# A change to a kernel

A Trainium2 kernel in raw Bass. Each change is traced through the code before it is run; then its result is given, and at the end why.

## The inputs

From the reference program:

~~~python
D_MODEL = 1024
BATCH = 1
SEQ = 128
DEPTH = 1
DEC_BATCH = 1
DEC_SEQ = 512
PAST_LEN = 128
GRID_W = 64
POOL_WIDTH = 512
POOL_GROUPS = 4
POOL_GROUP_DIM = POOL_WIDTH // POOL_GROUPS
POOL_WINDOWS = (2, 4, 8, 16)
N_RET_HEADS = 4
RET_DK = 128
RET_DV = 256
RET_QK_WIDTH = N_RET_HEADS * RET_DK
RET_V_WIDTH = N_RET_HEADS * RET_DV
IN_WIDTH = POOL_WIDTH + 2 * RET_QK_WIDTH + 2 * RET_V_WIDTH
RET_CHUNK = 128
N_BRANCHES = 2
N_EXPERTS = 16
EXPERT_FF = 2816
EC_CAPACITY_FACTOR = 2
ROPE_BASE = 10000.0
EPS = 1e-6
kernel_name = "hybrid_pool_retention_ec_moe_diffusion_step"
_drawn_inputs = setup_inputs
def setup_inputs(seed: int = 0) -> dict:
    key = jax.random.key(seed)
    ks = jax.random.split(key, 26)
    f32 = jnp.float32
    nrm = lambda k, shape, s: jax.random.normal(k, shape, f32) * s
    gamma0 = 1.0 - 2.0 ** (-5.0 - np.arange(N_RET_HEADS, dtype=np.float32))
    decay_init = jnp.asarray(np.log(-np.log(gamma0)).astype(np.float32))
    return {
        "x_prompt": nrm(ks[0], (BATCH, SEQ, D_MODEL), 1.0),
        "x_sample": nrm(ks[1], (DEC_BATCH, DEC_SEQ, D_MODEL), 1.0),
        "c": nrm(ks[2], (DEC_BATCH, D_MODEL), 1.0),
        "state_ret": nrm(ks[3], (DEC_BATCH, DEPTH, 2, N_RET_HEADS, RET_DK, RET_DV), 1.0),
        "c_ctx": nrm(ks[4], (D_MODEL,), 1.0),
        "w_ada": nrm(ks[5], (DEPTH, D_MODEL, 6 * D_MODEL), 0.5 * D_MODEL ** -0.5),
        "b_ada": nrm(ks[6], (DEPTH, 6 * D_MODEL), 0.02),
        "norm1_g": 1.0 + nrm(ks[7], (DEPTH, D_MODEL), 0.02),
        "w_in": nrm(ks[8], (DEPTH, D_MODEL, IN_WIDTH), D_MODEL ** -0.5),
        "w_pool": nrm(ks[9], (DEPTH, POOL_GROUPS, POOL_GROUP_DIM, POOL_GROUP_DIM), POOL_GROUP_DIM ** -0.5),
        "pool_scale": 1.0 + nrm(ks[10], (DEPTH, POOL_WIDTH), 0.02),
        "w_pool_out": nrm(ks[11], (DEPTH, POOL_WIDTH, D_MODEL), POOL_WIDTH ** -0.5),
        "ret_decay": decay_init[None, None, :] + nrm(ks[12], (DEPTH, 2, N_RET_HEADS), 0.05),
        "ret_gn_g": 1.0 + nrm(ks[13], (DEPTH, RET_V_WIDTH), 0.02),
        "w_ret_out": nrm(ks[14], (DEPTH, RET_V_WIDTH, D_MODEL), RET_V_WIDTH ** -0.5),
        "w_branch_gate": nrm(ks[15], (DEPTH, D_MODEL, N_BRANCHES * D_MODEL), D_MODEL ** -0.5),
        "b_branch_gate": nrm(ks[16], (DEPTH, N_BRANCHES * D_MODEL), 0.02),
        "w_out": nrm(ks[17], (DEPTH, D_MODEL, D_MODEL), D_MODEL ** -0.5),
        "norm2_g": 1.0 + nrm(ks[18], (DEPTH, D_MODEL), 0.02),
        "w_router": nrm(ks[19], (DEPTH, D_MODEL, N_EXPERTS), D_MODEL ** -0.5),
        "w_exp_gate": nrm(ks[20], (DEPTH, N_EXPERTS, D_MODEL, EXPERT_FF), D_MODEL ** -0.5),
        "w_exp_up": nrm(ks[21], (DEPTH, N_EXPERTS, D_MODEL, EXPERT_FF), D_MODEL ** -0.5),
        "w_exp_down": nrm(ks[22], (DEPTH, N_EXPERTS, EXPERT_FF, D_MODEL), EXPERT_FF ** -0.5),
        "final_norm_g": 1.0 + nrm(ks[23], (D_MODEL,), 0.02),
    }
def setup_inputs(seed=0):
    import zlib
    import numpy as np
    out = dict(_drawn_inputs(seed))
    spreads = {}
    factors = {'pool_scale': 8.0,
     'ret_gn_g': 8.0,
     'b_branch_gate': 8.0,
     'norm2_g': 8.0,
     'final_norm_g': 2.907}
    for name, (base, spread) in spreads.items():
        noise = np.random.default_rng([zlib.crc32(name.encode()), seed]).standard_normal(out[name].shape)
        drawn = base * np.exp(spread * noise) if base else spread * noise
        out[name] = __import__('jax').numpy.asarray(drawn.astype(out[name].dtype))
    for name, factor in factors.items():
        out[name] = (out[name] * factor).astype(out[name].dtype)
    return out
~~~

## The kernel

This version passes the check below. Parts that the changes do not touch are left out, as marked.

~~~python
import numpy as np
import concourse.bass as bass
from concourse import mybir
from contextlib import ExitStack
F32 = mybir.dt.float32
F32R = mybir.dt.float32r
I32 = mybir.dt.int32
U32 = mybir.dt.uint32
ALU = mybir.AluOpType
ACT = mybir.ActivationFunctionType
AX = mybir.AxisListType
P = 128
D = 1024
KT = D // P
L_S, L_P = 512, 128
NS = L_S // P
NT = NS + 1
T = L_S + L_P
HALF = T // 2
# ... lines 20 to 22 left out
DK = 128
DV = 256
NE = 16
FF = 2816
C_S, C_P = 2 * L_S // NE, 2 * L_P // NE
CAP = C_S + C_P
GRID_W = 64
EPS = 1e-6
WB = 2048
# ... lines 32 to 37 stand in the diff
CHUNKS = ((0, 512), (512, 1024), (1024, FH))
EB = 2 * FH
PER = 4
NB = 6 * PER
RAW_E = 2 * PER
SPLIT_E = 3
DOWN_AT, DOWN_N = (0, 3, 6, 9), (3, 3, 3, 2)
# ... lines 45 to 63 left out
    row, col = (tok // GRID_W).astype(np.float32), (tok % GRID_W).astype(np.float32)
# ... lines 65 to 75 left out
def trunk_blocks():
    ada = [("ada", b) for b in range(24)]
# ... lines 78 to 81 left out
BLOCKS = trunk_blocks()
INDEX = {b: n for n, b in enumerate(BLOCKS)}
QKV = BLOCKS[8:16]
BRANCH = BLOCKS[32:]
def acc_units():
    out = []
    out += [(("ada", b, 0), "act") for b in range(8)]
    for b in QKV:
        out += [(b + (lt,), "act") for lt in range(NT)]
    for h in range(H):
        out += [(("kvf", h, lt), "state") for lt in (0, 1, 2)] + [(("kvb", h, lt), "state") for lt in (3, 2, 1)]
        out += [(("kvf", h, 4), "dve"), (("kvb", h, 4), "dve")]
        for lt in range(NT + 1):
            if lt < NT:
                out.append((("sc", h, lt), "dve"))
            if lt:
                out.append((("o", h, lt - 1), "act"))
            if lt < 4:
                out.append((("ada", 8 + 4 * h + lt, 0), "act"))
# ... lines 101 to 109 stand in the diff
    return out
def tr_units():
    out = [(("vec", 0, 0), "act"), (("h", 0, 0), "h"), (("h", 0, 1), "h")]
    for b in QKV[:4]:
        for lt in range(NT):
# ... lines 115 to 120 left out
    for h in range(H):
        if h:
# ... lines 123 to 131 stand in the diff
    def __init__(self, units, banks):
        self.at = {u: i for i, (u, _) in enumerate(units)}
        self.engine = [e for _, e in units]
        self.banks = banks
        self.n = len(units)
    def bank(self, u):
        return self.banks[self.at[u] % len(self.banks)]
    def full(self, u):
        return self.at[u] + 1
    def previous(self, u):
# ... lines 142 to 146 left out
            n *= 4
        if self.engine[i] == "product":
# ... lines 149 to 154 stand in the diff
          w_router, w_exp_gate, w_exp_up, w_exp_down, final_norm_g, tables, y_prompt, y_sample, new_state):
    ctx = ExitStack()
    with ctx:
        base = 16512
        def at(name, offset, shape, dt=F32):
            return nc.alloc_sbuf_tensor_at(name, shape, dt, offset=base + offset)
        A, X, CC, RT, HT, M0 = 0, 45056, 65536, 116736, 141312, 174080
        act_hi, act_lo = at("act_hi", A, [P, KT, T], F32R), at("act_lo", A + 20480, [P, KT, T], F32R)
# ... lines 163 to 166 left out
        x2 = at("x2", X, [P, NT, D])
# ... lines 168 to 180 left out
        raw_t = at("raw_t", RT, [P, RAW_T, WB])
        wt_hi, wt_lo = at("wt_hi", HT, [P, SPLIT_T, WB], F32R), at("wt_lo", HT + 16384, [P, SPLIT_T, WB], F32R)
# ... lines 183 to 203 left out
        kpow = misc("kpow", [P, 2])
        edge = misc("edge", [P, 4, 16])
        mv = misc("mv", [P, NT, 2])
        small = misc("small", [P, 64])
        wr_sb = misc("wr_sb", [P, KT, NE])
        wp_sb = misc("wp_sb", [P, 4, P])
        dead = place[0]
# ... lines 211 to 223 left out
        rtmp = at("rtmp", dead + 6912, [P, 2, HALF])
        g1_b = at("g1_b", dead + 9472, [P, 2, D])
        gs2_b = at("gs2_b", dead + 17664, [P, 2, D])
        adar = at("adar", dead + 25856, [96, P])
        assert dead + 25856 + 512 <= 229344 - base
        raw_e = [at("raw_e0", CC, [P, PER * EB]), at("raw_e1", A, [P, PER * EB])]
# ... lines 230 to 258 stand in the diff
        ada_ps = bank[7]
        h2_dram = nc.dram_tensor("h2_scratch", (T, D), F32, kind="Internal").ap()
        acc_dram = nc.dram_tensor("acc_scratch", (T, D), F32, kind="Internal").ap()
        ada_dram = nc.dram_tensor("ada_scratch", (96, P), F32, kind="Internal").ap()
        def sem(name):
            return ctx.enter_context(nc.semaphore(name))
        s_x = [sem(f"s_x{i}") for i in range(NT)]
        s_cond, s_const, s_decay, s_s0 = sem("s_cond"), sem("s_const"), sem("s_decay"), [sem("s_s0a"), sem("s_s0b")]
        s_pow = sem("s_pow")
        w_landed = [sem(f"w_landed{i}") for i in range(RAW_T)]
        w_hi_done, w_lo_done, ada_done = sem("w_hi_done"), sem("w_lo_done"), sem("ada_done")
        acc_full = sem("acc_full")
        acc_read = {"act": sem("acc_read_act"), "dve": sem("acc_read_dve")}
        tr_full = sem("tr_full")
        tr_read = {"act": sem("tr_read_act"), "dve": sem("tr_read_dve")}
        s_scond, s_ada0, s_ada, s_gs = sem("s_scond"), sem("s_ada0"), sem("s_ada"), sem("s_gs")
        s_x2, s_fg = sem("s_x2done"), sem("s_fg")
        s_ms, s_sqrt, s_rstd, s_xn = sem("s_ms"), sem("s_sqrt"), sem("s_rstd"), sem("s_xn")
# ... lines 277 to 281 left out
        s_state, s_outst, s_stdma = sem("s_state"), sem("s_outst"), sem("s_stdma")
        s_mv, s_osq, s_on = sem("s_mv"), sem("s_osq"), sem("s_on")
        s_adar, s_adaw, s_bc = sem("s_adar"), sem("s_adaw"), sem("s_bc")
        s_gsil, s_gmul, s_ghi, s_glo = sem("s_gsil"), sem("s_gmul"), sem("s_ghi"), sem("s_glo")
        acc_read["state"], acc_read["product"] = s_state, s_gmul
        s_pool, s_pooled = sem("s_pool"), sem("s_pooled")
# ... lines 288 to 294 stand in the diff
        e_landed = [sem(f"e_landed{i}") for i in range(RAW_E)]
        e_hi, e_lo, e_used = sem("e_hi"), sem("e_lo"), sem("e_used")
        e_silu, e_hid, e_tr, e_tr_hi, e_tr_split = (sem(n) for n in ("e_silu", "e_hid", "e_tr", "e_tr_hi", "e_tr_split"))
        e_free = [sem(f"e_free{i}") for i in range(2)]
        s_hold = sem("s_hold")
        e_out, e_idx, e_gath, s_g2 = sem("e_out"), sem("e_idx"), sem("e_gath"), sem("s_g2")
        s_eps, s_fin, s_y, s_out = sem("s_eps"), [sem(f"s_fin{i}") for i in range(NT)], sem("s_y"), sem("s_out")
        block = ctx.enter_context(nc.Block())
        def x_dram(lt):
# ... lines 304 to 313 stand in the diff
        def wait_raw_free(eng, n):
            before = n - RAW_T
            if 0 <= before < WHOLE:
                eng.wait_ge(acc_full, ACC.full(("ada", before, 0)))
            elif before >= WHOLE:
                eng.wait_ge(w_lo_done, before - WHOLE + 1)
        def e_raw(n):
            return raw_e[n % RAW_E // PER][:, n % PER * EB:(n % PER + 1) * EB]
# ... lines 322 to 331 left out
        def _(sp):
# ... lines 333 to 367 left out
        def _(pool):
# ... lines 369 to 474 left out
            for cnd in range(2):
                pool.dma_start(sh2_b[cnd].rearrange("p (j q) -> p j q", j=8),
                               ada_row(3, cnd).to_broadcast([P, 8, P])).then_inc(s_sh2, 16)
            for y in range(24, 40):
                ct, f = divmod(y - 24, 2)
                pool.wait_ge(s_ghi, y + 1)
# ... lines 481 to 497 stand in the diff
            def hold():
                nc.gpsimd.tensor_tensor(small[:, 62:64], kpow[:], kpow[:], ALU.add).then_inc(s_hold, 1)
            def gather():
                pool.indirect_dma_start(x_rows[:], None, h2_dram, bass.IndirectOffsetOnAxis(idx_gather[:, 0:1], 0))\
                    .then_inc(e_gath, 16)
            def scatter():
                pool.indirect_dma_start(acc_dram, bass.IndirectOffsetOnAxis(idx_scatter[:, 0:1], 0), out_rows[:], None,
                                        compute_op=ALU.add).then_inc(s_acc, 16)
# ... lines 506 to 511 stand in the diff
                    pool.wait_ge(e_tr, NG * e + 2)
                    pool.wait_ge(s_hold, 2 * e + 1)
# ... lines 514 to 523 left out
        def qk_t(s, tr):
# ... lines 525 to 527 left out
            dst = (q_t if kind == "q" else k_t)[:, 2 * i:2 * i + 2, lt * P:(lt + 1) * P]
# ... lines 529 to 537 left out
        def _(act):
            steps = [0]
            def tick(ins):
                steps[0] += 1
                ins.then_inc(act_step, 1)
                act.wait_ge(act_step, steps[0])
            load_vectors(act, 4, 8)
            def split(m):
                if m >= len(BLOCKS):
                    return
# ... lines 548 to 555 stand in the diff
            def tr(u):
                act.wait_ge(tr_full, TR.full(u))
                return bank[TR.bank(u)]
            def decay_tables():
                act.wait_ge(s_decay, 16)
                nc.scalar.activation(lgam[:], lgam[:], ACT.Exp).then_inc(s_exp, 1)
# ... lines 562 to 652 left out
            for m in range(32, 52):
# ... lines 654 to 668 left out
                for cc in range(4 if kind == "po" else 2):
                    for f in range(2):
# ... lines 671 to 684 left out
                        elif kind in ("sr", "sp"):
# ... lines 686 to 689 left out
                            dst, b0 = (mix, 8) if kind == "sr" else (sig_p, 0)
                            nc.scalar.activation(dst[:, ct, span], src, ACT.Sigmoid, bias=bbg[:, b0 + ct:b0 + ct + 1])\
                              .then_inc(acc_read["act"], 1)
                        elif kind == "po":
                            ct = 4 * i + cc
                            z = 2 * ct + f
                            act.wait_ge(s_gmul, 24 + z + 1)
# ... lines 697 to 725 stand in the diff
                                     bank[2 + i][:, 0:4 * CAP].rearrange("p (a b) -> p a b", a=4), ACT.Copy).then_inc(e_tr_hi, 1)
            def hid_hi(e, g):
                act.wait_ge(e_tr, NG * e + 2 + g + 1)
                t0, n = FTH * (g // 2) + TILE_EDGE[g % 2], TILE_EDGE[g % 2 + 1] - TILE_EDGE[g % 2]
# ... lines 730 to 740 stand in the diff
                for n in range(NB):
                    if n in TR_AFTER:
# ... lines 743 to 745 left out
                    if n + SPLIT_E < NB:
# ... lines 747 to 749 left out
                    if n in (3, 11):
                        half = n // RAW_E
                        act.wait_ge(e_used, e * NB + n + 1 + SPLIT_E)
                        act.wait_ge(e_hid, 6 * e + 3 * half + 3)
                        for c, (c0, c1) in enumerate(CHUNKS):
                            nc.scalar.activation(silu_g[:, c0:c1], bank[c][0:CAP, 0:c1 - c0], ACT.Silu).then_inc(e_silu, 1)
# ... lines 756 to 766 stand in the diff
                nc.scalar.activation(y_sq[:, lt % 2, :], y_tile[:, lt, :], ACT.Square, accum_out=small[:, lt:lt + 1])\
                  .then_inc(act_step, 1)
# ... lines 769 to 772 left out
        def _(dve):
            steps = [0]
            def tick(ins):
                steps[0] += 1
                ins.then_inc(dve_step, 1)
                dve.wait_ge(dve_step, steps[0])
            def split(m):
                if m >= len(BLOCKS):
# ... lines 781 to 788 stand in the diff
            def tr(u):
                dve.wait_ge(tr_full, TR.full(u))
                return bank[TR.bank(u)]
            def decay_tables():
                dve.wait_ge(s_exp, 1)
                nc.vector.tensor_scalar(lgam[:], lgam[:], -1.0, None, ALU.mult).then_inc(s_lgam, 1)
# ... lines 795 to 934 left out
            for m in range(32, 52):
# ... lines 936 to 950 left out
                for cc in range(4 if kind == "po" else 2):
                    for f in range(2):
# ... lines 953 to 972 left out
                        elif kind == "po":
# ... lines 974 to 980 left out
                            nc.vector.tensor_tensor(rtmp[:, z % 2, :], src, sig_p[:, ct, span], ALU.mult)\
                              .then_inc(acc_read["dve"], 1)
                            dve.wait_ge(acc_read["dve"], DVE_READ[kind, i, cc, f])
                            nc.vector.tensor_tensor(rtmp[:, z % 2, :], rtmp[:, z % 2, :], mix[:, ct, span], ALU.add)\
                              .then_inc(s_gmul, 1)
                            z += 1
# ... lines 987 to 1056 stand in the diff
                    cur = aff_t[:, src, lo:lo + n]
                    tick(nc.vector.max(top_v[:, o], cur))
                    nc.vector.max_index(top_i[:, o], top_v[:, o], cur).then_inc(s_top, 1)
                    if r + 1 < cap // 8:
# ... lines 1061 to 1067 stand in the diff
            nc.vector.tensor_copy(idx_all[:], src[0:CAP, 0:NE]).then_inc(s_idx, 1)
            dve.wait_ge(s_idx, 1)
            nc.vector.tensor_copy(idx_gather[:], idx_all[:, 0:1]).then_inc(e_idx, 1)
            src = tr(("ga", 0, 0))
            nc.vector.tensor_copy(gate_all[:], src[0:CAP, 0:NE]).then_inc(s_idx, 1)
            dve.wait_ge(s_idx, 2)
            def x_lo(e, i):
                dve.wait_ge(e_tr_hi, NG * e + i + 1)
                nc.vector.tensor_tensor(xs_lo[:, 4 * i:4 * i + 4, :],
                                        bank[2 + i][:, 0:4 * CAP].rearrange("p (a b) -> p a b", a=4),
                                        xs_hi[:, 4 * i:4 * i + 4, :].bitcast(F32), ALU.subtract).then_inc(e_tr_split, 1)
            def hid_lo(e, g):
                dve.wait_ge(e_tr_hi, NG * e + 2 + g + 1)
                t0, n = FTH * (g // 2) + TILE_EDGE[g % 2], TILE_EDGE[g % 2 + 1] - TILE_EDGE[g % 2]
# ... lines 1082 to 1093 stand in the diff
            def expert(e, last):
                if not last:
                    dve.wait_ge(e_gath, 16 * e + 16)
                    nc.vector.tensor_copy(idx_gather[:], idx_all[:, bass.ds(e + 1, 1)]).then_inc(e_idx, 1)
                for n in range(NB):
# ... lines 1099 to 1106 left out
                    if n == 13:
                        dve.wait_ge(s_acc, 16 * NT + 16 * e)
                        col = slice(e, e + 1) if isinstance(e, int) else bass.ds(e, 1)
# ... lines 1110 to 1137 left out
        def _(pe):
            mm = nc.tensor.matmul
            def acc(u):
                before = ACC.previous(u)
                if before:
                    pe.wait_ge(acc_read[before[0]], before[1])
                return bank[ACC.bank(u)]
            def tr(u):
                before = TR.previous(u)
                if before:
                    pe.wait_ge(tr_read[before[0]], before[1])
                return bank[TR.bank(u)]
            def transpose(dst, src):
                n = src.shape[0]
                return nc.tensor.transpose(dst, src, ident[0:n, 0:n])
# ... lines 1153 to 1179 left out
            def by_tokens(b, hi, lo, after=None):
                m = INDEX[b]
                pe.wait_ge(w_lo_done, m - WHOLE + 1)
                wh = wt_hi[:, m % SPLIT_T, :].rearrange("p (k f) -> p k f", k=KT)
                wl = wt_lo[:, m % SPLIT_T, :].rearrange("p (k f) -> p k f", k=KT)
                for lt in range(NT):
                    if b == ("q", 0):
                        if lt + 1 < NT:
                            h_transpose(lt + 1)
                        pe.wait_ge(s_hlo, 2 * lt + 2)
                    o = acc(b + (lt,))[:, 0:256]
                    sl = slice(lt * P, (lt + 1) * P)
                    pairs = [pr for k in range(KT) for pr in ((hi[:, k, sl], wh[:, k, :]), (lo[:, k, sl], wh[:, k, :]),
                                                               (hi[:, k, sl], wl[:, k, :]))]
                    three(o, pairs, 3 * KT).then_inc(acc_full, 1)
                    if after:
                        after(lt)
                return m
# ... lines 1198 to 1261 left out
            for h in range(H):
# ... lines 1263 to 1270 left out
                for lt in range(NT + 1):
# ... lines 1272 to 1274 left out
                    if lt:
# ... lines 1276 to 1279 left out
                        if t < NS:
                            mm(o, qf[:, t, :], s0[:, h % 2, 0, :] if t == 0 else states[:, t - 1, :], start=False, stop=False)
                            ins = mm(o, qb[:, t, :], s0[:, h % 2, 1, :] if t == 3 else states[:, 3 + 2 - t, :],
# ... lines 1283 to 1290 left out
            for m in range(32, 52):
# ... lines 1292 to 1295 left out
                if b == ("sp", 0):
                    pe.wait_ge(s_pooled, 1)
                    pe.wait_ge(s_const, 16 * N_CONST)
                    for g in range(4):
                        for f in range(2):
                            mm(acc(("pg", g, f))[:, 0:HALF], wp_sb[:, g, :], pooled[:, g, f * HALF:(f + 1) * HALF],
                               start=True, stop=True).then_inc(acc_full, 1)
                if b == ("po", 0):
                    pe.wait_ge(s_glo, 24)
                hi, lo = {"ro": (ret_hi, ret_lo), "po": (py_hi, py_lo)}.get(kind, (act_hi, act_lo))
                by_channels(b, hi, lo, 4 if kind == "po" else KT, 512 if kind == "po" else 256)
                if b == ("g", 0):
# ... lines 1308 to 1349 stand in the diff
            def x_group(e, i):
                pe.wait_ge(e_gath, 16 * e + 16)
                for a in range(4):
                    k = 4 * i + a
                    ins = transpose(bank[2 + i][:, a * CAP:(a + 1) * CAP], x_rows[:, k * P:(k + 1) * P])
                ins.then_inc(e_tr, 1)
            def hid_group(e, g):
# ... lines 1357 to 1362 left out
                for i in range(n):
                    ins = transpose(bank[HID_BANK[g]][:, i * CAP:(i + 1) * CAP], hid[:, (t0 + i) * P:(t0 + i + 1) * P])
# ... lines 1365 to 1414 left out
HID_BANK = (6, 7, 0, 1)
TR_AFTER = {8: 0, 9: 1, 16: 2, 17: 3}
X_AFTER = {18: 0, 19: 1}
N_CONST = 6
N_VEC = 108
def _counts(units, engine):
    out, n = {}, 0
    for u, e in units:
        if e == engine:
# ... lines 1424 to 1430 stand in the diff
ACT_READ_U = [ACT_READ["u", g // 2, g % 2, 1] for g in range(4)]
ACT_READ_O = {(h, lt): ACT_READ["o", h, lt] for h in range(H) for lt in range(NT)}
ACT_READ_G = [ACT_READ["g", z // 4, z // 2 % 2, z % 2] for z in range(16)]
ACT_READ_SR = ACT_READ["sr", 3, 1, 1]
# ... lines 1435 to 1441 stand in the diff
        "w_router", "w_exp_gate", "w_exp_up", "w_exp_down", "final_norm_g"]
_OUTS = [(1, L_P, D), (1, L_S, D), (1, 1, 2, H, DK, DV)]
# ... lines 1444 to 1459 left out
~~~

## The check

Each version is built for the chip and then run in the instruction-level simulator with its race detector on. The run must end, and the outputs must be finite and agree with the reference within bounds. A version can fail by a data race, a semaphore race, a deadlock, NaN or inf, wrong values, a read of memory that it has not written, or a refusal by the build. The simulator fills memory that was never written with NaN and refuses most reads of bytes that still belong to an earlier tile. The race detector takes semaphore waits and drains, with what follows from them, as order. Queue order serves between TensorE's matmuls and transposes, except in the row-tile case below; on another engine it does not order a compute instruction's write after an earlier compute instruction's read, whatever the distance. It also counts as data races, when nothing orders them, two engines on one PSUM bank and 32-partition quadrant, reads included; two matmuls from different row tiles of one tiling mode into one bank and quadrant; and two Pool instructions in which different Q7 cores both read or both write the same 16 partitions, the cores being counted from each operand's start partition. A wait on an engine's compute instruction covers its earlier compute instructions. Most reads of SBUF or PSUM bytes last written under another tensor's name are refused, padding included.

## Change 1, to the kernel above

~~~diff
--- before.py
+++ after.py
@@ -32,6 +32,7 @@
 RAW_T = 3
 SPLIT_T = 2
 WHOLE = 8
+ORDER = (4, 0, 1, 2, 3)
 FT = FF // P
 FTH = FT // 2
 FH = FF // 2
@@ -101,9 +102,7 @@
     for b in BRANCH:
         if b == ("sp", 0):
             out += [(("pg", g, f), "product") for g in range(4) for f in range(2)]
-        if b[0] == "wo":
-            out += [(b + (lt,), "dve") for lt in range(NT)]
-        else:
+        if b[0] != "wo":
             engine = "act" if b[0] in ("g", "u", "sr", "sp") else "dve"
             n = 4 if b[0] == "po" else 2
             out += [(b + (c, f), engine) for c in range(n) for f in range(2)]
@@ -123,9 +122,11 @@
             out += [(("on", h - 1, lt), "act") for lt in range(NT)]
     out += [(("ada", 0, 0), "act")]
     out += [(("on", H - 1, lt), "act") for lt in range(NT)]
-    for lt in range(NT):
+    for lt in ORDER:
         out += [(("h2", lt, 0), "act"), (("h2", lt, 1), "act")]
-    out += [(("af", 0, 0), "act"), (("af", 1, 0), "act")]
+        if lt == ORDER[2]:
+            out += [(("af", 1, 0), "act")]
+    out += [(("af", 0, 0), "act")]
     out += [(("ix", 0, 0), "dve"), (("ga", 0, 0), "dve")]
     return out
 class Plan:
@@ -149,6 +150,10 @@
             n += 16
         return self.engine[i], n
 ACC = Plan(acc_units(), (0, 1, 2, 3, 4))
+LAST_IN = {ACC.banks[i % 5]: i for i in range(ACC.n - 5, ACC.n)}
+OLDEST = sorted(LAST_IN, key=lambda b: LAST_IN[b])
+WO_BANKS = ((7, OLDEST[0]), (OLDEST[1], OLDEST[2]), (OLDEST[3], OLDEST[4]))
+LG_BANK = {lt: OLDEST[4] if lt == NS else OLDEST[3] for lt in range(NT)}
 TR = Plan(tr_units(), (5, 6))
 def build(nc, x_prompt, x_sample, c, state_ret, c_ctx, w_ada, b_ada, norm1_g, w_in, w_pool, pool_scale,
           w_pool_out, ret_decay, ret_gn_g, w_ret_out, w_branch_gate, b_branch_gate, w_out, norm2_g,
@@ -230,29 +235,31 @@
         SP0 = CC + 45056
         we_hi = [at(f"we_hi{i}", SP0 + o, [P, EB], F32R) for i, o in enumerate((0, 22528, 45056))]
         we_lo = [at(f"we_lo{i}", o, [P, EB], F32R) for i, o in enumerate((SP0 + 11264, SP0 + 33792, X))]
-        h2 = at("h2", SP0 + 22528, [P, 3, D])
-        x2_sq = at("x2_sq", SP0 + 11264, [P, D])
-        h2_t = at("h2_t", HT + 8192, [P, 2, D])
+        wo_hi = [wt_hi[:, 0, :], wt_hi[:, 1, :], at("wo_hi2", CC, [P, WB], F32R)[:], at("wo_hi3", CC + 40960, [P, WB], F32R)[:]]
+        wo_lo = [wt_lo[:, 0, :], wt_lo[:, 1, :], at("wo_lo2", CC + 8192, [P, WB], F32R)[:],
+                 at("wo_lo3", CC + 24576, [P, WB], F32R)[:]]
+        r_tmp = [at("r_tmp0", CC + 49152, [P, 512]), at("r_tmp1", dead + 4096, [P, 512])]
+        x2_sq = at("x2_sq", RT, [P, D])
+        h2_t = at("h2_t", RT + 8192, [P, 2, D])
+        h2 = at("h2", RT + 16384, [P, 2, D])
         sh2_b = [at("sh2_sample", dead + 26400, [P, D]), at("sh2_prompt", dead, [P, D])]
-        lg_t = at("lg_t", HT + 16384, [NE, T])
-        aff = at("aff", HT + 18944, [P, NT, NE])
-        aff_t = at("aff_t", HT + 19264, [NE, 2, T])
-        top_v = at("top_v", HT + 24384, [NE, CAP])
-        top_i = at("top_i", HT + 24704, [NE, CAP], U32)
-        top_f = at("top_f", HT + 25024, [NE, CAP])
-        assert HT + 25344 <= SP0 + 56320 and SP0 + 56320 == HT + 25600
+        aff_t = at("aff_t", dead + 4096, [NE, 2, T])
+        aff = at("aff", dead + 30496, [P, NT, NE])
+        top_v = at("top_v", dead + 30816, [NE, CAP])
+        top_i = at("top_i", dead + 31136, [NE, CAP], U32)
+        top_f = at("top_f", dead + 31456, [NE, CAP])
         hd_hi, hd_lo = at("hd_hi", HT + 25600, [P, FT, CAP], F32R), at("hd_lo", dead, [P, FT, CAP], F32R)
         x_rows, out_rows = at("x_rows", X + 11264, [CAP, D]), at("out_rows", X + 15360, [CAP, D])
         silu_g, hid = at("silu_g", dead + 7040, [CAP, FH]), at("hid", dead + 12672, [CAP, FH])
         g2_rows = at("g2_rows", dead + 18304, [CAP, D])
         xs_hi, xs_lo = at("xs_hi", dead + 22400, [P, KT, CAP], F32R), at("xs_lo", dead + 24960, [P, KT, CAP], F32R)
         fg_b = at("fg_b", dead + 27520, [P, D])
-        idx_all = at("idx_all", dead + 31616, [CAP, NE], I32)
-        gate_all = at("gate_all", dead + 31680, [CAP, NE])
-        gate_cur = at("gate_cur", dead + 31744, [CAP, 1])
-        idx_gather = at("idx_gather", dead + 31776, [CAP, 1], I32)
-        idx_scatter = at("idx_scatter", dead + 31808, [CAP, 1], I32)
-        assert dead + 31840 <= 229344 - base, dead
+        idx_all = at("idx_all", dead + 31776, [CAP, NE], I32)
+        gate_all = at("gate_all", dead + 31840, [CAP, NE])
+        gate_cur = at("gate_cur", dead + 31904, [CAP, 1])
+        idx_gather = at("idx_gather", dead + 31936, [CAP, 1], I32)
+        idx_scatter = at("idx_scatter", dead + 31968, [CAP, 1], I32)
+        assert dead + 32000 <= 229344 - base, dead
         y_tile = at("y_tile", CC, [P, NT, D])
         y_sq = at("y_sq", CC + 20480, [P, 2, D])
         bank = [ctx.enter_context(nc.psum_tensor(f"bank{i}", [P, 512], F32)) for i in range(8)]
@@ -288,7 +295,8 @@
         s_x2in = [sem(f"s_x2in{i}") for i in range(NT)]
         s_mixfree = sem("s_mixfree")
         dve_step, act_step = sem("dve_step"), sem("act_step")
-        s_sh2, s_lg, s_lgt, s_lg_rows = sem("s_sh2"), sem("s_lg"), sem("s_lgt"), sem("s_lg_rows")
+        s_sh2, s_lg = sem("s_sh2"), sem("s_lg")
+        wo_full, wo_read = sem("wo_full"), sem("wo_read")
         s_h2, s_h2w, s_acc = sem("s_h2"), [sem(f"s_h2w{i}") for i in range(NT)], sem("s_acc")
         s_rmax, s_rexp, s_aff = sem("s_rmax"), sem("s_rexp"), sem("s_aff")
         s_top, s_idx = sem("s_top"), sem("s_idx")
@@ -304,10 +312,12 @@
             return x_sample[0, lt * P:(lt + 1) * P, :] if lt < NS else x_prompt[0]
         def w_source(b):
             kind, i = b
-            col = {"ada": 0, "u": 0, "q": 512, "k": 1024, "v": 1536, "g": 2560, "sr": D, "ro": 0, "sp": 0, "wo": 0}
-            mat = {"ada": w_ada, "sr": w_branch_gate, "sp": w_branch_gate, "ro": w_ret_out, "wo": w_out}
+            col = {"ada": 0, "u": 0, "q": 512, "k": 1024, "v": 1536, "g": 2560, "sr": D, "ro": 0, "sp": 0}
+            mat = {"ada": w_ada, "sr": w_branch_gate, "sp": w_branch_gate, "ro": w_ret_out}
             if kind == "po":
                 return w_pool_out[0, :, i * 512:(i + 1) * 512].rearrange("(k p) f -> p k f", p=P), 512
+            if kind == "wo":
+                return w_out[0, 256 * i:256 * (i + 1), :].rearrange("(k p) f -> p k f", p=P), D
             m = mat.get(kind, w_in)
             o = col[kind] + 256 * i
             return m[0, :, o:o + 256].rearrange("(k p) f -> p k f", p=P), 256
@@ -481,17 +491,16 @@
                 nc.gpsimd.tensor_tensor(act_lo[:, ct, f * HALF:(f + 1) * HALF], rtmp[:, y % 2, :],
                                         act_hi[:, ct, f * HALF:(f + 1) * HALF].bitcast(F32), ALU.subtract).then_inc(s_glo, 1)
             pool.wait_ge(s_mixfree, 1)
-            for lt in range(NT):
+            for lt in ORDER:
                 pool.dma_start(x2[:, lt, :], x_dram(lt)).then_inc(s_x2in[lt], 16)
-            for lt in range(NT):
-                pool.wait_ge(s_h2, lt + 1)
+            for i, lt in enumerate(ORDER):
+                pool.wait_ge(s_h2, 2 * i + 2)
                 pool.dma_start(acc_dram[lt * P:(lt + 1) * P, :], x2[:, lt, :]).then_inc(s_acc, 16)
-                pool.dma_start(h2_dram[lt * P:(lt + 1) * P, :], h2[:, lt % 3, :]).then_inc(s_h2w[lt], 16)
+                pool.dma_start(h2_dram[lt * P:(lt + 1) * P, :], h2[:, i % 2, :]).then_inc(s_h2w[lt], 16)
             pool.wait_ge(s_acc, 16 * NT)
             for lt in range(NT):
                 pool.wait_ge(s_h2w[lt], 16)
-            pool.wait_ge(tr_full, TR.full(("h2", NT - 1, 1)))
-            pool.dma_start(fg_b[:], final_norm_g.rearrange("(a n) -> a n", a=1).to_broadcast([P, D])).then_inc(s_fg, 16)
+            pool.wait_ge(tr_full, TR.full(("h2", ORDER[-1], 1)))
             for cnd, lo, n in ((0, 0, C_S), (1, C_S, C_P)):
                 pool.dma_start(g2_rows[lo:lo + n, :].rearrange("p (j q) -> p j q", j=8),
                                ada_row(5, cnd).to_broadcast([n, 8, P])).then_inc(s_g2, 16)
@@ -506,6 +515,8 @@
             pool.wait_ge(e_idx, 1)
             hold()
             gather()
+            pool.wait_ge(s_idx, 2)
+            pool.dma_start(fg_b[:], final_norm_g.rearrange("(a n) -> a n", a=1).to_broadcast([P, D])).then_inc(s_fg, 16)
             def expert(e, last):
                 if not last:
                     pool.wait_ge(e_idx, 2 * e + 2)
@@ -548,8 +559,9 @@
                 n = m
                 act.wait_ge(w_landed[n % RAW_T], 16 * (n // RAW_T + 1))
                 if m >= WHOLE + SPLIT_T:
-                    act.wait_ge(acc_full, LAST_UNIT[BLOCKS[m - SPLIT_T]])
-                nc.scalar.activation(wt_hi[:, m % SPLIT_T, :], raw_t[:, n % RAW_T, :], ACT.Copy).then_inc(w_hi_done, 1)
+                    act.wait_ge(acc_full, LAST_UNIT[BLOCKS[min(m - SPLIT_T, INDEX["po", 1])]])
+                dst = wo_hi[m - INDEX["wo", 0]] if m >= INDEX["wo", 0] else wt_hi[:, m % SPLIT_T, :]
+                nc.scalar.activation(dst, raw_t[:, n % RAW_T, :], ACT.Copy).then_inc(w_hi_done, 1)
             def acc(u):
                 act.wait_ge(acc_full, ACC.full(u))
                 return bank[ACC.bank(u)]
@@ -697,29 +709,44 @@
                             nc.scalar.activation(act_hi[:, ct, span], rtmp[:, z % 2, :], ACT.Copy).then_inc(s_ghi, 1)
             for m in range(52, 56):
                 split(m + 1)
-            for lt in range(NT):
-                act.wait_ge(s_x2, 3 * NT + lt + 1)
-                tick(nc.scalar.activation(x2_sq[:], x2[:, lt, :], ACT.Square, accum_out=small[:, lt:lt + 1]))
-                act.wait_ge(s_rstd, 3 + lt)
-                nc.scalar.activation(small[:, 16 + lt:17 + lt], small[:, 8 + lt:9 + lt], ACT.Sqrt).then_inc(s_sqrt, 1)
             def e_split(e, n):
                 act.wait_ge(e_landed[n % RAW_E], 16 * (NB // RAW_E) * e + 16 * (n // RAW_E + 1))
                 act.wait_ge(e_used, e * NB + n + 1)
                 nc.scalar.activation(we_hi[n % SPLIT_E][:], e_raw(n), ACT.Copy).then_inc(e_hi, 1)
-            for lt in range(NT):
-                for i in range(2):
-                    if lt >= 2 and i == 0:
-                        act.wait_ge(s_lg, lt - 1)
-                    src = tr(("h2", lt, i))
-                    nc.scalar.activation(h2_t[:, lt % 2, i * 512:(i + 1) * 512], src[:, :], ACT.Copy)\
+            def norm_root(i):
+                lt = ORDER[i]
+                act.wait_ge(s_x2, 2 * i + 2)
+                tick(nc.scalar.activation(x2_sq[:], x2[:, lt, :], ACT.Square, accum_out=small[:, lt:lt + 1]))
+                nc.scalar.activation(small[:, 16 + lt:17 + lt], small[:, lt:lt + 1], ACT.Sqrt, bias=small[:, 46:47],
+                                     scale=1.0 / D).then_inc(s_sqrt, 1)
+            def h2_to_t(i):
+                if i >= 2:
+                    act.wait_ge(s_lg, i - 1)
+                for j in range(2):
+                    src = tr(("h2", ORDER[i], j))
+                    nc.scalar.activation(h2_t[:, i % 2, j * 512:(j + 1) * 512], src[:, :], ACT.Copy)\
                       .then_inc(tr_read["act"], 1)
-                if lt == 1:
-                    e_split(0, 0)
-            act.wait_ge(s_rmax, 1)
-            nc.scalar.activation(aff[:], aff[:], ACT.Exp).then_inc(s_rexp, 1)
-            for i, n in ((0, L_S), (1, L_P)):
+            def exp_aff(group, lo, n):
+                act.wait_ge(s_rmax, group + 1)
+                nc.scalar.activation(aff[:, lo:lo + n, :], aff[:, lo:lo + n, :], ACT.Exp).then_inc(s_rexp, 1)
+            def aff_to_t(i, n):
                 src = tr(("af", i, 0))
                 nc.scalar.activation(aff_t[:, 0, i * L_S:i * L_S + n], src[0:NE, 0:n], ACT.Copy).then_inc(tr_read["act"], 1)
+            act.wait_ge(s_eps, 1)
+            norm_root(0)
+            norm_root(1)
+            h2_to_t(0)
+            norm_root(2)
+            h2_to_t(1)
+            exp_aff(0, NS, 1)
+            h2_to_t(2)
+            aff_to_t(1, L_P)
+            norm_root(3)
+            h2_to_t(3)
+            norm_root(4)
+            h2_to_t(4)
+            exp_aff(1, 0, NS)
+            aff_to_t(0, L_S)
             def x_hi(e, i):
                 act.wait_ge(e_tr, NG * e + i + 1)
                 nc.scalar.activation(xs_hi[:, 4 * i:4 * i + 4, :],
@@ -730,11 +757,12 @@
                 nc.scalar.activation(hd_hi[:, t0:t0 + n, :],
                                      bank[HID_BANK[g]][:, 0:n * CAP].rearrange("p (a b) -> p a b", a=n), ACT.Copy)\
                   .then_inc(e_tr_hi, 1)
+            e_split(0, 0)
             for lt in range(NT):
                 act.wait_ge(s_h2w[lt], 16)
             e_split(0, 1)
+            e_split(0, 2)
             act.wait_ge(s_idx, 2)
-            e_split(0, 2)
             x_hi(0, 0)
             x_hi(0, 1)
             def expert(e, last):
@@ -756,11 +784,10 @@
             with act.Fori(0, NE - 1) as e:
                 expert(e, False)
             expert(NE - 1, True)
-            act.wait_ge(s_eps, 1)
-            nc.scalar.activation(small[:, 60:61], small[:, 50:51], ACT.Sqrt).then_inc(s_sqrt, 1)
+            nc.scalar.activation(small[:, 60:61], small[:, 46:47], ACT.Sqrt).then_inc(s_sqrt, 1)
             def root(lt):
                 act.wait_ge(act_step, NT + lt + 1)
-                nc.scalar.activation(small[:, 16 + lt:17 + lt], small[:, lt:lt + 1], ACT.Sqrt, bias=small[:, 50:51],
+                nc.scalar.activation(small[:, 16 + lt:17 + lt], small[:, lt:lt + 1], ACT.Sqrt, bias=small[:, 46:47],
                                      scale=1.0 / D).then_inc(s_sqrt, 1)
             for lt in range(NT):
                 act.wait_ge(s_fin[lt], 16)
@@ -781,8 +808,9 @@
                     return
                 n = m
                 dve.wait_ge(w_hi_done, m - WHOLE + 1)
-                nc.vector.tensor_tensor(wt_lo[:, m % SPLIT_T, :], raw_t[:, n % RAW_T, :],
-                                        wt_hi[:, m % SPLIT_T, :].bitcast(F32), ALU.subtract).then_inc(w_lo_done, 1)
+                j = m - INDEX["wo", 0]
+                lo, hi = (wo_lo[j], wo_hi[j]) if j >= 0 else (wt_lo[:, m % SPLIT_T, :], wt_hi[:, m % SPLIT_T, :])
+                nc.vector.tensor_tensor(lo, raw_t[:, n % RAW_T, :], hi.bitcast(F32), ALU.subtract).then_inc(w_lo_done, 1)
             def acc(u):
                 dve.wait_ge(acc_full, ACC.full(u))
                 return bank[ACC.bank(u)]
@@ -987,70 +1015,53 @@
             dve.wait_ge(s_glo, z)
             nc.vector.tensor_copy(small[:, 61:62], kpow[:, 0:1]).then_inc(s_mixfree, 1)
             nc.vector.tensor_copy(small[:, 59:60], kpow[:, 0:1]).then_inc(e_lo, RAW_E)
-            nc.vector.tensor_copy(small[:, 60:61], kpow[:, 0:1]).then_inc(e_free[0], 1)
+            nc.vector.memset(small[:, 46:47], EPS).then_inc(s_eps, 1)
+            for i in range(1, 4):
+                split(INDEX["wo", i])
             dve.wait_ge(s_bc, 64)
-            def residual(i, lt):
+            def residual(i):
+                lt = ORDER[i]
                 cnd = int(lt == NS)
-                cs = slice(i * 256, (i + 1) * 256)
-                src = acc(("wo", i, lt))[:, 0:256]
+                dve.wait_ge(s_x2in[lt], 16)
+                for c in range(2):
+                    n = 2 * i + c
+                    cs = slice(c * 512, (c + 1) * 512)
+                    dve.wait_ge(wo_full, n + 1)
+                    if n >= 2:
+                        dve.wait_ge(s_x2, n - 1)
+                    nc.vector.tensor_tensor(r_tmp[c][:], bank[WO_BANKS[i % 3][c]][:, :], g1_b[:, cnd, cs], ALU.mult)\
+                      .then_inc(wo_read, 1)
+                    dve.wait_ge(wo_read, n + 1)
+                    nc.vector.tensor_tensor(x2[:, lt, cs], x2[:, lt, cs], r_tmp[c][:], ALU.add).then_inc(s_x2, 1)
+            def second_norm(i):
+                lt = ORDER[i]
+                cnd = int(lt == NS)
+                dve.wait_ge(s_sqrt, 2 + i)
+                tick(nc.vector.reciprocal(small[:, 24 + lt:25 + lt], small[:, 16 + lt:17 + lt]))
+                if i >= 2:
+                    dve.wait_ge(s_h2w[ORDER[i - 2]], 16)
+                    dve.wait_ge(tr_full, TR.full(("h2", ORDER[i - 2], 1)))
                 if i == 0:
-                    dve.wait_ge(s_x2in[lt], 16)
-                tmp = rtmp[:, (NT * i + lt) % 2, 0:256]
-                if NT * i + lt >= 2:
-                    dve.wait_ge(s_x2, NT * i + lt - 1)
-                nc.vector.tensor_tensor(tmp, src, g1_b[:, cnd, cs], ALU.mult).then_inc(acc_read["dve"], 1)
-                dve.wait_ge(acc_read["dve"], DVE_READ["wo", i, lt])
-                nc.vector.tensor_tensor(x2[:, lt, cs], x2[:, lt, cs], tmp, ALU.add).then_inc(s_x2, 1)
-            def mean_square(lt):
-                dve.wait_ge(act_step, lt + 1)
-                nc.vector.tensor_scalar(small[:, 8 + lt:9 + lt], small[:, lt:lt + 1], 1.0 / D, EPS, ALU.mult, ALU.add)\
-                  .then_inc(s_rstd, 1)
-            def second_norm(lt):
-                cnd = int(lt == NS)
-                dve.wait_ge(s_sqrt, 2 + lt)
-                tick(nc.vector.reciprocal(small[:, 24 + lt:25 + lt], small[:, 16 + lt:17 + lt]))
-                if lt >= 3:
-                    dve.wait_ge(s_h2w[lt - 3], 16)
-                    dve.wait_ge(tr_full, TR.full(("h2", lt - 3, 1)))
-                tick(nc.vector.scalar_tensor_tensor(out=h2[:, lt % 3, :], in0=x2[:, lt, :], scalar=small[:, 24 + lt:25 + lt],
-                                                    in1=gs2_b[:, cnd, :], op0=ALU.mult, op1=ALU.mult))
-                if lt == 0:
                     dve.wait_ge(s_sh2, 32)
-                nc.vector.tensor_tensor(h2[:, lt % 3, :], h2[:, lt % 3, :], sh2_b[cnd][:], ALU.add).then_inc(s_h2, 1)
-            for i in range(4):
-                split(52 + i + 1)
-                for lt in range(NT):
-                    residual(i, lt)
-                    if i == 3 and lt >= 2:
-                        second_norm(lt - 2)
-                    if i == 3 and lt >= 1:
-                        mean_square(lt - 1)
-            mean_square(NT - 1)
-            second_norm(NT - 2)
-            second_norm(NT - 1)
-            def e_split(e, n):
-                dve.wait_ge(e_hi, e * NB + n + 1)
-                nc.vector.tensor_tensor(we_lo[n % SPLIT_E][:], e_raw(n), we_hi[n % SPLIT_E][:].bitcast(F32), ALU.subtract)\
-                  .then_inc(e_lo, 1)
-            dve.wait_ge(s_h2, NT)
-            for lt in range(NT):
-                dve.wait_ge(s_lg, lt + 1)
-                nc.vector.tensor_copy(lg_t[:, lt * P:(lt + 1) * P], bank[lt][0:NE, 0:P]).then_inc(s_lgt, 1)
-                if lt == 1:
-                    e_split(0, 0)
-            dve.wait_ge(s_lg, NT + 1)
-            nc.vector.tensor_copy(aff[:], bank[7][:, 0:NT * NE].rearrange("p (a b) -> p a b", a=NT)).then_inc(s_lg_rows, 1)
-            dve.wait_ge(s_lg_rows, 1)
-            tick(nc.vector.reduce_max(small[:, 48:48 + NT], aff[:], AX.X))
-            nc.vector.tensor_tensor(aff[:], aff[:], small[:, 48:48 + NT].unsqueeze(2).to_broadcast([P, NT, NE]),
-                                    ALU.subtract).then_inc(s_rmax, 1)
-            dve.wait_ge(s_rexp, 1)
-            tick(nc.vector.reduce_sum(small[:, 48:48 + NT], aff[:], AX.X))
-            tick(nc.vector.reciprocal(small[:, 40:40 + NT], small[:, 48:48 + NT]))
-            nc.vector.tensor_tensor(aff[:], aff[:], small[:, 40:40 + NT].unsqueeze(2).to_broadcast([P, NT, NE]),
-                                    ALU.mult).then_inc(s_aff, 1)
-            dve.wait_ge(tr_read["act"], TR_READ_AF)
-            for lo, n, cap, c0 in ((0, L_S, C_S, 0), (L_S, L_P, C_P, C_S)):
+                for c in range(2):
+                    cs = slice(c * 512, (c + 1) * 512)
+                    tick(nc.vector.scalar_tensor_tensor(out=h2[:, i % 2, cs], in0=x2[:, lt, cs],
+                                                        scalar=small[:, 24 + lt:25 + lt], in1=gs2_b[:, cnd, cs],
+                                                        op0=ALU.mult, op1=ALU.mult))
+                    nc.vector.tensor_tensor(h2[:, i % 2, cs], h2[:, i % 2, cs], sh2_b[cnd][:, cs], ALU.add).then_inc(s_h2, 1)
+            def softmax(group, lo, n):
+                dve.wait_ge(s_lg, 1 if group == 0 else NT)
+                lg = bank[LG_BANK[lo]][:, lo * NE:(lo + n) * NE].rearrange("p (a b) -> p a b", a=n)
+                rows = aff[:, lo:lo + n, :]
+                a, b = small[:, 48 + lo:48 + lo + n], small[:, 40 + lo:40 + lo + n]
+                tick(nc.vector.reduce_max(a, lg, AX.X))
+                nc.vector.tensor_tensor(rows, lg, a.unsqueeze(2).to_broadcast([P, n, NE]), ALU.subtract).then_inc(s_rmax, 1)
+                dve.wait_ge(s_rexp, group + 1)
+                tick(nc.vector.reduce_sum(a, rows, AX.X))
+                tick(nc.vector.reciprocal(b, a))
+                nc.vector.tensor_tensor(rows, rows, b.unsqueeze(2).to_broadcast([P, n, NE]), ALU.mult).then_inc(s_aff, 1)
+            def top_k(group, lo, n, cap, c0):
+                dve.wait_ge(tr_read["act"], TR_ACT["af", group, 0])
                 src = 0
                 for r in range(cap // 8):
                     o = slice(c0 + 8 * r, c0 + 8 * r + 8)
@@ -1061,7 +1072,25 @@
                         tick(nc.vector.match_replace(out=aff_t[:, 1 - src, lo:lo + n], in_to_replace=top_v[:, o],
                                                      in_values=cur, imm_value=-1.0))
                         src = 1 - src
+            residual(0)
+            residual(1)
+            second_norm(0)
+            second_norm(1)
+            residual(2)
+            second_norm(2)
+            softmax(0, NS, 1)
+            residual(3)
+            second_norm(3)
+            top_k(1, L_S, L_P, C_P, C_S)
+            residual(4)
+            second_norm(4)
+            softmax(1, 0, NS)
+            top_k(0, 0, L_S, C_S, 0)
             dve.wait_ge(s_top, CAP // 8)
+            def e_split(e, n):
+                dve.wait_ge(e_hi, e * NB + n + 1)
+                nc.vector.tensor_tensor(we_lo[n % SPLIT_E][:], e_raw(n), we_hi[n % SPLIT_E][:].bitcast(F32), ALU.subtract)\
+                  .then_inc(e_lo, 1)
             tick(nc.vector.tensor_copy(top_f[:], top_i[:]))
             nc.vector.tensor_scalar(top_f[:, C_S:CAP], top_f[:, C_S:CAP], float(L_S), None, ALU.add).then_inc(s_top, 1)
             src = tr(("ix", 0, 0))
@@ -1082,12 +1111,12 @@
                 nc.vector.tensor_tensor(hd_lo[:, t0:t0 + n, :],
                                         bank[HID_BANK[g]][:, 0:n * CAP].rearrange("p (a b) -> p a b", a=n),
                                         hd_hi[:, t0:t0 + n, :].bitcast(F32), ALU.subtract).then_inc(e_tr_split, 1)
+            e_split(0, 0)
             e_split(0, 1)
             x_lo(0, 0)
             x_lo(0, 1)
             dve.wait_ge(s_acc, 16 * NT)
             e_split(0, 2)
-            nc.vector.memset(small[:, 50:51], EPS).then_inc(s_eps, 1)
             nc.vector.tensor_copy(small[:, 58:59], kpow[:, 0:1]).then_inc(e_hid, 3)
             nc.vector.tensor_copy(small[:, 57:58], kpow[:, 0:1]).then_inc(e_out, 2)
             dve.wait_ge(s_g2, 32)
@@ -1308,42 +1337,89 @@
                     pe.wait_ge(s_ada, 1)
                     transpose(tr(("ada", 0, 0))[0:96, 0:P], ada_t[:].rearrange("p a b -> p (a b)")).then_inc(tr_full, 1)
                     on_transpose(H - 1)
-            pe.wait_ge(s_glo, 40)
-            for i in range(4):
-                by_tokens(("wo", i), act_hi, act_lo)
-            def h2_transpose(lt):
-                pe.wait_ge(s_h2, lt + 1)
-                for i in range(2):
-                    o = tr(("h2", lt, i))
+            def wo_banks(i):
+                for c in range(2):
+                    b = WO_BANKS[i % 3][c]
+                    if i >= 3:
+                        pe.wait_ge(wo_read, 2 * (i - 3) + c + 1)
+                    elif b in LAST_IN:
+                        pe.wait_ge(acc_read["dve"], DVE_READ[ACC_UNITS[LAST_IN[b]]])
+            def wo_mm(i, j, c, kk, z):
+                k = 2 * j + kk
+                sl = slice(ORDER[i] * P, (ORDER[i] + 1) * P)
+                a = (act_hi, act_lo, act_hi)[z][:, k, sl]
+                w = (wo_hi, wo_hi, wo_lo)[z][j][:, kk * D + c * 512:kk * D + (c + 1) * 512]
+                return mm(bank[WO_BANKS[i % 3][c]][:, :], a, w, start=k == 0 and z == 0, stop=k == KT - 1 and z == 2)
+            def wo_chunk(i, c):
+                for j in range(4):
+                    for kk in range(2):
+                        for z in range(3):
+                            ins = wo_mm(i, j, c, kk, z)
+                ins.then_inc(wo_full, 1)
+            def h2_transpose(i):
+                lt = ORDER[i]
+                for j in range(2):
+                    pe.wait_ge(s_h2, 2 * i + j + 1)
+                    o = tr(("h2", lt, j))
                     for a in range(4):
-                        k = 4 * i + a
-                        ins = transpose(o[:, a * P:(a + 1) * P], h2[:, lt % 3, k * P:(k + 1) * P])
-                        if k == 0 and lt == 0:
-                            ins.then_inc(e_used, SPLIT_E)
-                        if k == 1 and lt == 0:
-                            ins.then_inc(e_free[1], 1)
+                        k = 4 * j + a
+                        ins = transpose(o[:, a * P:(a + 1) * P], h2[:, i % 2, k * P:(k + 1) * P])
                     ins.then_inc(tr_full, 1)
-            h2_transpose(0)
-            pe.wait_ge(acc_read["dve"], DVE_READ["wo", 3, NT - 1])
-            pe.wait_ge(s_const, 16 * N_CONST)
-            for lt in range(NT):
-                if lt + 1 < NT:
-                    h2_transpose(lt + 1)
+            def router(i):
+                lt = ORDER[i]
                 pe.wait_ge(tr_read["act"], TR_READ_H2[lt])
                 for k in range(KT):
-                    ins = mm(bank[lt][0:NE, 0:P], wr_sb[:, k, :], h2_t[:, lt % 2, k * P:(k + 1) * P],
+                    ins = mm(bank[LG_BANK[lt]][:, lt * NE:(lt + 1) * NE], h2_t[:, i % 2, k * P:(k + 1) * P], wr_sb[:, k, :],
                              start=k == 0, stop=k == KT - 1)
+                    if i == 3 and k == 0:
+                        ins.then_inc(e_free[0], 1)
+                    if i == 3 and k == 1:
+                        ins.then_inc(e_free[1], 1)
+                    if i == 3 and k == 2:
+                        ins.then_inc(e_used, SPLIT_E)
                 ins.then_inc(s_lg, 1)
-            pe.wait_ge(s_lgt, NT)
-            for lt in range(NT):
-                ins = transpose(bank[7][:, lt * NE:(lt + 1) * NE], lg_t[:, lt * P:(lt + 1) * P])
-            ins.then_inc(s_lg, 1)
-            pe.wait_ge(s_aff, 1)
-            for i, tiles in ((0, range(NS)), (1, (NS,))):
-                o = tr(("af", i, 0))
+            def aff_transpose(group, tiles):
+                pe.wait_ge(s_aff, 2 - group)
+                o = tr(("af", group, 0))
                 for lt in tiles:
                     ins = transpose(o[0:NE, (lt % NS) * P:(lt % NS + 1) * P], aff[:, lt, :])
                 ins.then_inc(tr_full, 1)
+            for j in range(4):
+                pe.wait_ge(w_lo_done, INDEX["wo", j] - WHOLE + 1)
+                for i in range(2):
+                    if j == 0:
+                        wo_banks(i)
+                    for kk in range(2):
+                        if i == 0:
+                            pe.wait_ge(s_glo, 24 + 2 * (2 * j + kk + 1))
+                        for z in range(3):
+                            for c in range(2):
+                                ins = wo_mm(i, j, c, kk, z)
+                                if j == 3 and kk == 1 and z == 2:
+                                    ins.then_inc(wo_full, 1)
+            pe.wait_ge(s_const, 16 * N_CONST)
+            wo_banks(2)
+            wo_chunk(2, 0)
+            wo_chunk(2, 1)
+            h2_transpose(0)
+            wo_banks(3)
+            wo_chunk(3, 0)
+            pe.wait_ge(wo_read, 6)
+            router(0)
+            h2_transpose(1)
+            wo_chunk(3, 1)
+            router(1)
+            h2_transpose(2)
+            aff_transpose(1, (NS,))
+            wo_banks(4)
+            wo_chunk(4, 0)
+            router(2)
+            h2_transpose(3)
+            wo_chunk(4, 1)
+            router(3)
+            h2_transpose(4)
+            router(4)
+            aff_transpose(0, range(NS))
             pe.wait_ge(s_top, CAP // 8 + 1)
             transpose(tr(("ix", 0, 0))[0:CAP, 0:NE], top_f[:]).then_inc(tr_full, 1)
             transpose(tr(("ga", 0, 0))[0:CAP, 0:NE], top_v[:]).then_inc(tr_full, 1)
@@ -1424,7 +1500,8 @@
             n += 1
             out[u] = n
     return out
-LAST_UNIT = {b: max(ACC.full(u) for u in ACC.at if u[:2] == b and len(u) > 2) for b in BLOCKS}
+LAST_UNIT = {b: max(ACC.full(u) for u in ACC.at if u[:2] == b and len(u) > 2) for b in BLOCKS if b[0] != "wo"}
+ACC_UNITS = [u for u, _ in acc_units()]
 ACT_READ = _counts(acc_units(), "act")
 DVE_READ = _counts(acc_units(), "dve")
 TR_ACT = _counts(tr_units(), "act")
@@ -1435,7 +1512,6 @@
 ACT_READ_SP = ACT_READ["sp", 3, 1, 1]
 DVE_READ_RO = DVE_READ["ro", 3, 1, 1]
 TR_READ_ON = [TR_ACT["on", h, NT - 1] for h in range(H)]
-TR_READ_AF = TR_ACT["af", 1, 0]
 TR_READ_H2 = [TR_ACT["h2", lt, 1] for lt in range(NT)]
 _INS = ["x_prompt", "x_sample", "c", "state_ret", "c_ctx", "w_ada", "b_ada", "norm1_g", "w_in", "w_pool", "pool_scale",
         "w_pool_out", "ret_decay", "ret_gn_g", "w_ret_out", "w_branch_gate", "b_branch_gate", "w_out", "norm2_g",
~~~

### Trace

1. Hunks in order.
- `ORDER` puts the prompt tile first.
- `acc_units` drops the "wo" units. `tr_units` reorders h2 and puts ("af",1) after the third tile.
- `LAST_IN`, `WO_BANKS` and `LG_BANK` assign PSUM banks by hand.
- SBUF: wo tiles and `r_tmp0` in CC, `x2_sq`/`h2_t`/`h2` in RT, `r_tmp1`/`aff_t` at dead+4096, `aff`/top tiles at dead+30496 and up.
- Semaphores `wo_full`/`wo_read` are new; `s_lgt`/`s_lg_rows` go.
- `w_source` gives w_out by 256 rows.
- Pool: `ORDER`, `s_h2` in halves, `fg_b` load moved.
- ACT: `norm_root`, `h2_to_t`, `exp_aff`, `aff_to_t`; EPS in column 46.
- DVE: `residual`, `second_norm`, `softmax`, `top_k` interleaved.
- PE: `wo_mm`, `router`, new points for `e_free`, `e_used`.

2. Weights. `WB`=2048 = 2 x 1024, so block j holds rows 256j..256j+255, and `kk * D + c * 512` with `k = 2 * j + kk` picks the right rows and columns. The load body that uses the second return value is left out. Blocks 52 and 53 take slots 0 and 1 of `wt_hi`; the clamped waits are the last units of blocks 50 and 51, the slots' previous users. Blocks 54 and 55 go to CC: `wo_hi2` 0..8192, `wo_lo2` 8192..16384, `wo_lo3` 24576..32768, `wo_hi3` 40960..49152, `r_tmp0` 49152..51200, which ends exactly at RT (116736-65536=51200).

3. Could ACT overwrite `sig_p` or `mix`, should they lie in CC, while DVE reads them? ACT reaches split(54) only after its po loop, where `act.wait_ge(s_gmul, 24 + z + 1)` reached 40. That increment sits on DVE's last `mix` read, and the po matmuls are covered by `acc_full`. So the po-phase readers are finished whatever the omitted addresses are.

4. RT reuse. `raw_t` slots are 8192 bytes; blocks 54, 55, 53 sit in slots 0, 1, 2. `x2_sq` takes RT..+4096, `h2_t` +8192..16384, `h2` +16384..24576. The first writer, ACT in `norm_root(0)`, waits `s_x2`>=2; DVE increments that after splits 53 to 55. DVE writes `h2` later still, and its splits waited on `w_hi_done`. All raw reads precede.

5. Banks. The wo sets are (7,O0), (O1,O2), (O3,O4). The first trips wait on `DVE_READ[ACC_UNITS[LAST_IN[b]]]`; po is a "dve" unit. Bank 7 has no wait: its earlier ada use lies before `pe.wait_ge(s_ada, 1)`. Trip i=3 waits `wo_read` 1 and 2, trip 4 waits 3 and 4, which are the reads of trips 0 and 1. `wo_full` counts 1,2 for i=0, 3,4 for i=1, through 10; `residual` waits 2i+c+1. The j-outer loop keeps four groups open, each in its own bank, so the zero-region rule of the Trainium skill's PSUM page is respected.

6. Do logits disturb each other or meet a DVE read? `router(0)` writes O4 after `wo_read` 6, hence after both reads of trip 2. Routers 1 to 4 write O3 in disjoint columns, one complete group after another; the Trainium skill's PSUM page says a new first matmul clears bits, not data, so finished columns survive. `softmax(0)` reads O4, which nobody writes then; `softmax(1)` waits `s_lg` 5. One PSUM tensor input per DVE instruction, which is legal.

7. `r_tmp1` is dead+4096..6144 and `aff_t` dead+4096..9216. Is `aff_t` written while residuals 3 and 4 still run? Group 1 starts at element 512: its row-0 bytes are dead+6144..6656, starting where `r_tmp1` ends. Its row-1 bytes are dead+8704..9216, on the finished `rtmp`. Group 0 does cover `r_tmp1`, but ACT writes it after `softmax(1)`, which follows `residual(4)` on DVE and passes through `s_aff`, PE and `tr_full`. No byte is read under a stale name.

8. Deadlock walk. ACT does roots 0 and 1 on `s_x2` 2 and 4; DVE then runs `second_norm(0)` on `s_sqrt` 2. PE runs trip 2, h2T(0), half of trip 3, then waits `wo_read` 6. DVE's `residual(2)` needs from PE only `wo_full` 5 and 6, already given. `router(0)` needs `h2_to_t(0)`, which ACT issues before root 2. `softmax(0)` gets `s_lg` 1 and `s_rexp` 1. h2T(2) and af1 follow. Root 3 needs `s_x2` 8 from `wo_full` 7 and 8, issued before `router(1)`. h2T(3) needs root 3, and `residual(4)`'s second half needs `wo_chunk(4, 1)` after that; DVE finishes `second_norm(3)` first. `top_k(1)` waits only for af1. The last trip closes through h2T(4), `router(4)`, `s_aff` 2. TR order agrees on PE and ACT. No cycle.

9. Same-engine order. `r_tmp[c]` reuse waits `s_x2` n-1, the add two back. The x2 read in `second_norm` follows DVE's write by way of `s_x2` and `s_sqrt`. `h2` slot reuse at i>=2 waits both the DMA and the transpose. `h2_t` reuse waits `s_lg` i-1. Each scalar statistic is ticked. EPS column 46 lies clear of 40..44 and 48..52, and `s_eps` is waited before its first read.

10. Expert buffers. `raw_e0` is CC..+45056, now freed by `router(3)` k=0, after PE's last wo matmul. `we_hi0` (110592..121856) covers parts of `wo_hi3`, `r_tmp0`, `x2_sq`; ACT writes it after `aff_to_t(0)`, past all of them. `we_lo0` covers `h2_t`, finished by `s_lg` 5. `we_hi1` covers `h2`; ACT waits every `s_h2w` first. `we_lo2` covers x2, behind `s_acc`. `e_used` reaches 3 at k=2.

11. `fg_b` is dead+27520..31616, over `sh2_sample`, `aff` and the top tiles. Pool now waits `s_idx` 2, after PE transposed `top_f` and `top_v` and DVE copied them. `idx_all` begins at 31776, beyond it. `g2_rows` over `gs2_b` waits the last h2 transpose. The end grows by 160 bytes to dead+32000; `dead` comes from omitted lines, so the total cannot be formed.

12. `act_step` still has five ticks here, so the final `NT + lt + 1` holds; `s_sqrt` still gains five and then one. The removed `s_rstd` increments had the removed ACT wait as printed reader; the final DVE lines are left out, and the final root uses a bias, needing none.

13. No fault was found. The riskiest access is `aff_t` over `r_tmp1`, closed by `aff_t[:, 0, i * L_S:i * L_S + n]` starting at dead+6144 for the early group. A pass is expected, with residual risk in the omitted lines.

Verdict before the run: it passes the check (chance of passing: 83 in 100).

### Result

The version passed the check. It also gave the right result on a Trainium2 chip.

## Why change 1 passed

A near version failed with a data race:

~~~text
PsumBankConflict: PSUM bank conflict (core 0): PE WRITE(bank0) and the earlier DVE READ(bank0) both use PSUM bank 0, partitions 0-31, and nothing orders them: the earlier instruction is DVE instruction #423 and engine PE is only synchronized with DVE instructions through #416.
Prior Instruction I-2817 : DVE TensorTensor wait:S[dve_step]>=104 out=[dt.float32@aff_132_set+64:[[80, 128], [1, 16]]] in=[dt.float32@bank0_set+64:[[512, 128], [1, 16]], dt.float32@small_91_set+52:[[64, 128], [1, 1], [0, 16]]] op=AluOpType.subtract  update:S[s_rmax]++1
[cut]
~~~

From that version to this one:

~~~diff
--- before.py
+++ after.py
@@ -154,5 +154,5 @@
 OLDEST = sorted(LAST_IN, key=lambda b: LAST_IN[b])
 WO_BANKS = ((7, OLDEST[0]), (OLDEST[1], OLDEST[2]), (OLDEST[3], OLDEST[4]))
-LG_BANK = OLDEST[3]
+LG_BANK = {lt: OLDEST[4] if lt == NS else OLDEST[3] for lt in range(NT)}
 TR = Plan(tr_units(), (5, 6))
 def build(nc, x_prompt, x_sample, c, state_ret, c_ctx, w_ada, b_ada, norm1_g, w_in, w_pool, pool_scale,
@@ -1052,5 +1052,5 @@
             def softmax(group, lo, n):
                 dve.wait_ge(s_lg, 1 if group == 0 else NT)
-                lg = bank[LG_BANK][:, lo * NE:(lo + n) * NE].rearrange("p (a b) -> p a b", a=n)
+                lg = bank[LG_BANK[lo]][:, lo * NE:(lo + n) * NE].rearrange("p (a b) -> p a b", a=n)
                 rows = aff[:, lo:lo + n, :]
                 a, b = small[:, 48 + lo:48 + lo + n], small[:, 40 + lo:40 + lo + n]
@@ -1370,5 +1370,5 @@
                 pe.wait_ge(tr_read["act"], TR_READ_H2[lt])
                 for k in range(KT):
-                    ins = mm(bank[LG_BANK][:, lt * NE:(lt + 1) * NE], h2_t[:, i % 2, k * P:(k + 1) * P], wr_sb[:, k, :],
+                    ins = mm(bank[LG_BANK[lt]][:, lt * NE:(lt + 1) * NE], h2_t[:, i % 2, k * P:(k + 1) * P], wr_sb[:, k, :],
                              start=k == 0, stop=k == KT - 1)
                     if i == 3 and k == 0:
~~~

The easiest place to break is the prompt tile's softmax, which runs on DVE while PE is still producing logits for the sample tiles. `softmax(0, NS, 1)` starts at `s_lg` 1. After `router(0)`, PE goes on to `router(1)`. Its printed wait, `tr_read["act"]`, covers the transposes copied by ACT, not DVE's softmax reads. PE's first wait that covers them is `pe.wait_ge(s_aff, 2 - group)` in `aff_transpose(1, (NS,))`, which is issued later.

The line that keeps this right is `LG_BANK = {lt: OLDEST[4] if lt == NS else OLDEST[3] for lt in range(NT)}`. The prompt logits get a bank of their own. Trip 2 is the only wo trip on that bank, and `pe.wait_ge(wo_read, 6)` covers its reads.

The near version put all logits in `OLDEST[3]`, bank 0 by its message. The DVE instruction named there is the subtract: it reads bank 0 at column 64 (4 × 16) and increments `s_rmax`, so it is `softmax(0)`. The PE write is not named; it is likely `router(1)`. The columns differ, but the check's rule counts two engines on one bank and 32-partition quadrant as a race, and the Trainium skill's PSUM page says a different address there still collides. `softmax(1)` needs no second bank: it waits for `s_lg` 5, and PE then waits for `s_aff` 2.

The trace in hindsight. Step 6 decided it: `softmax(0)` reads O4, which no later router or wo trip writes, and `softmax(1)` waits for all five routers. The first of these is exactly what the near version lacked. Step 13 names `aff_t` over `r_tmp1` as the riskiest access; its byte addresses recount correctly, though the near run points to the logits bank.

Step 2 (the load body), step 5 (bank 7's earlier use) and step 11 (the space total) rest partly on left-out lines, and step 3 reasons around omitted addresses. The pass settles that none of them fails the check, and the chip run gave the right result.

To carry over. When a consumer is moved to overlap with its producer, check each PSUM read by bank and quadrant, not by column, against the other engine's next write to that bank, and find a wait of the writer that covers the read.
